# A change to a kernel

A Trainium2 kernel in raw Bass. Each change is traced through the code before it is run; then its result is given, and at the end why.

## The inputs

From the reference program:

~~~python
D_MODEL = 1024
BATCH = 1
SEQ = 256
DEPTH = 1
DEC_BATCH = 8
DEC_SEQ = 4
PAST_LEN = 2048
PAGE_SIZE = 128
D_MIX = D_MODEL
GLA_WIDTH = D_MIX // 2
GLA_HEADS = 4
GLA_DV = GLA_WIDTH // GLA_HEADS
GLA_KDIM = GLA_WIDTH // 2
GLA_DK = GLA_KDIM // GLA_HEADS
GLA_LOWRANK = 16
GLA_NORMALIZER = 16.0
HGRN_WIDTH = D_MIX - GLA_WIDTH
HGRN_EXPAND = 128
HGRN_HEADS = HGRN_WIDTH // HGRN_EXPAND
HGRN_DK = HGRN_EXPAND
HGRN_FDIM = HGRN_HEADS * HGRN_DK
HGRN_DV = HGRN_WIDTH // HGRN_HEADS
D_IN = 2 * GLA_KDIM + 2 * GLA_WIDTH + GLA_LOWRANK + 2 * HGRN_FDIM + 2 * HGRN_WIDTH
CHUNK = 64
N_EXPERTS = 32
TOP_K = 4
D_FF = D_MODEL
SWIGLU_LIMIT = 7.0
SWIGLU_ALPHA = 1.702
MOE_BLOCK = 128
PLE_DIM = 256
EPS = 1e-6
kernel_name = 'hymba_gla_hgrn2_moe_ple_step'
_drawn_inputs = setup_inputs
def setup_inputs(seed: int = 0) -> dict:
    key = jax.random.key(seed)
    ks = jax.random.split(key, 25)
    f32 = jnp.float32
    def nrm(k, shape, scale):
        return jax.random.normal(k, shape, f32) * scale
    return {
        'x_prompt': nrm(ks[0], (BATCH, SEQ, D_MODEL), 1.0),
        'x_sample': nrm(ks[1], (DEC_BATCH, DEC_SEQ, D_MODEL), 1.0),
        'p_prompt': nrm(ks[2], (DEPTH, BATCH, SEQ, PLE_DIM), 1.0),
        'p_sample': nrm(ks[3], (DEPTH, DEC_BATCH, DEC_SEQ, PLE_DIM), 1.0),
        'state_gla': nrm(ks[4], (DEPTH, DEC_BATCH, GLA_HEADS, GLA_DK, GLA_DV), 0.5),
        'state_hgrn': nrm(ks[5], (DEPTH, DEC_BATCH, HGRN_HEADS, HGRN_DK, HGRN_DV), 0.5),
        'g_mix': 1.0 + nrm(ks[6], (DEPTH, D_MODEL), 0.1),
        'w_in': nrm(ks[7], (DEPTH, D_MODEL, D_IN), D_MODEL ** -0.5),
        'w_gk2': nrm(ks[8], (DEPTH, GLA_LOWRANK, GLA_KDIM), GLA_LOWRANK ** -0.5),
        'b_gk2': nrm(ks[9], (DEPTH, GLA_KDIM), 0.1),
        'gn_gla': 1.0 + nrm(ks[10], (DEPTH, GLA_DV), 0.1),
        'lb_logits': nrm(ks[11], (DEPTH + 1, HGRN_FDIM), 0.1),
        'gn_hgrn': 1.0 + nrm(ks[12], (DEPTH, HGRN_DV), 0.1),
        'w_out': nrm(ks[13], (DEPTH, D_MIX, D_MODEL), D_MIX ** -0.5),
        'g_ffn': 1.0 + nrm(ks[14], (DEPTH, D_MODEL), 0.1),
        'w_router': nrm(ks[15], (DEPTH, D_MODEL, N_EXPERTS), D_MODEL ** -0.5),
        'b_router': nrm(ks[16], (DEPTH, N_EXPERTS), 0.01),
        'w_gu': nrm(ks[17], (DEPTH, N_EXPERTS, D_MODEL, 2 * D_FF), D_MODEL ** -0.5),
        'b_gu': nrm(ks[18], (DEPTH, N_EXPERTS, 2 * D_FF), 0.02),
        'w_dn': nrm(ks[19], (DEPTH, N_EXPERTS, D_FF, D_MODEL), D_FF ** -0.5),
        'b_dn': nrm(ks[20], (DEPTH, N_EXPERTS, D_MODEL), 0.02),
        'g_ple': 1.0 + nrm(ks[21], (DEPTH, D_MODEL), 0.1),
        'w_ple_gate': nrm(ks[22], (DEPTH, D_MODEL, D_MODEL), D_MODEL ** -0.5),
        'w_ple_proj': nrm(ks[23], (DEPTH, PLE_DIM, D_MODEL), PLE_DIM ** -0.5),
        'g_final': 1.0 + nrm(ks[24], (D_MODEL,), 0.1),
    }
def setup_inputs(seed=0):
    import zlib
    import numpy as np
    out = dict(_drawn_inputs(seed))
    spreads = {}
    factors = {'b_gu': 6.013, 'b_dn': 6.925, 'g_ple': 3.56}
    for name, (base, spread) in spreads.items():
        noise = np.random.default_rng([zlib.crc32(name.encode()), seed]).standard_normal(out[name].shape)
        drawn = base * np.exp(spread * noise) if base else spread * noise
        out[name] = __import__('jax').numpy.asarray(drawn.astype(out[name].dtype))
    for name, factor in factors.items():
        out[name] = (out[name] * factor).astype(out[name].dtype)
    return out
~~~

## The kernel

This version passes the check below. Parts that the changes do not touch are left out, as marked.

~~~python
from contextlib import ExitStack
import concourse.bass as bass
from concourse import mybir
F32 = mybir.dt.float32
I32 = mybir.dt.int32
U32 = mybir.dt.uint32
ALU = mybir.AluOpType
ACT = mybir.ActivationFunctionType
AX_X = mybir.AxisListType.X
P = 128
BANK = 512
EPS = 1e-6
SLOTS = 64
SWIGLU_LIMIT = 7.0
SWIGLU_ALPHA = 1.702
GLA_NORMALIZER = 16.0
CHUNK = 64
class Links:
    def __init__(self, eng, sem, base=0):
        self.eng, self.sem, self.base, self.n = eng, sem, base, 0
    def add(self, ins):
        self.n += 1
        ins.then_inc(self.sem, 1)
    def wait(self):
        self.eng.wait_ge(self.sem, self.base + self.n)
def build(nc, io, out):
    D = io["x_prompt"].shape[2]
    L = io["x_prompt"].shape[1]
    SB, SL = io["x_sample"].shape[:2]
    S = SB * SL
    T = L + S
    E = io["w_router"].shape[2]
    FF = io["w_dn"].shape[2]
    PLE = io["w_ple_proj"].shape[1]
    GH, GK, GV = io["state_gla"].shape[2:]
    HH, HK, HV = io["state_hgrn"].shape[2:]
    RANK = io["w_gk2"].shape[1]
    KD = D // P
    KF = FF // P
    TT = L // P
    NT = TT + 1
    NCH = L // CHUNK
    PAIRS = GH * GK // P
    HEADS = GH + HH
    KU = PAIRS + HH
    TOPK = 4
    BLOCKS = -(-T // SLOTS)
    assert GV == HV == HK == P and GK * 2 == P and L == TT * P and S <= 32 and BANK >= T
    tiles = [(t * P, P) for t in range(TT)] + [(L, S)]
    G = 4
# ... lines 51 to 59 left out
    NG = len(group_cols)
    Z_Q1, Z_K1, Z_Q2, Z_F2, Z_V, Z_I2, Z_G1, Z_G2 = 0, 2, 4, 8, 12, 16, 20, 24
    NZ = NG * G
    WSLOTS = 4
    UNITS = KD + KF // 2
    UCOLS = 2 * FF
    assert 2 * FF == 2 * D
    with ExitStack() as ctx:
        def sb(name, shape, dt=F32):
            return ctx.enter_context(nc.sbuf_tensor(name, shape, dt))
        def sem(name):
            return ctx.enter_context(nc.semaphore(name))
        ring = sb("ring", [P, UNITS * UCOLS])
        at = [0]
        def carve(*dims):
            n = 1
            for d in dims:
                n *= d
            v = ring[:, at[0]:at[0] + n]
            at[0] += n
            if len(dims) == 1:
                return v
            names = "abcd"[:len(dims)]
            return v.rearrange("p (" + " ".join(names) + ") -> p " + " ".join(names),
                               **{k: d for k, d in zip(names, dims)})
# ... lines 85 to 109 left out
        bc = KD * SLOTS
        xrow, xsel, gbuf, ubuf, sbuf, hid, hidT, yrow = (blk[:, i * bc:(i + 1) * bc] for i in range(8))
        assert 8 * bc <= WSLOTS * KD * P and KF == KD and bc == BANK == D // 2 == FF // 2
        tok = sb("tok", [P, NT, D])
        hT = sb("hT", [P, KD, T])
        aT = sb("aT", [P, KD, T])
        acc = sb("acc", [P, KD, T])
        s0 = sb("s0", [P, 2, SB, P])
        vmask = sb("vmask", [32, 2, SB, P])
        rinv = sb("rinv", [P, T])
        lnbuf = sb("lnbuf", [P, T])
        ident = sb("ident", [P, P])
        ones = sb("ones", [P, P])
        upper = sb("upper", [P, P])
# ... lines 124 to 127 left out
        seqmask = sb("seqmask", [32, SB])
        iota_i = ring[:, 0:BLOCKS * SLOTS].bitcast(I32)
        iota1 = sb("iota1", [P, BLOCKS * SLOTS])
        eps = sb("eps", [P, 1])
        NV = 4 * KD + PAIRS + 2 * HH + 2
        vec_rows = sb("vec_rows", [NV, P])
        vecT = sb("vecT", [P, NV])
        V_MIX, V_FFN, V_PLE, V_FIN, V_BGK = 0, KD, 2 * KD, 3 * KD, 4 * KD
        V_LB = V_BGK + PAIRS
        V_GN = V_LB + 2 * HH
# ... lines 138 to 144 left out
        bgu = sb("bgu", [P, 2 * FF])
        ehot = sb("ehot", [P, SLOTS])
        pT = sb("pT", [P, PLE // P, T])
        w_pp = sb("w_pp", [P, PLE // P, D])
# ... lines 149 to 160 left out
        cnt_i = sb("cnt_i", [1, E + 1], I32)
        sel = sb("sel", [P, NT, SLOTS])
        selg = sb("selg", [P, NT, 2, SLOTS])
        selT = sb("selT", [P, T])
        gateT = sb("gateT", [E, T])
        ps = ctx.enter_context(nc.psum_tensor("ps", [P, 8, BANK], F32))
# ... lines 167 to 250 left out
        sel_ready = sem("sel_ready")
        selg_ready = sem("selg_ready")
        xs_done = sem("xs_done")
        xs_copied = sem("xs_copied")
        gate_ready = sem("gate_ready")
        sigm_ready = sem("sigm_ready")
        hid_ready = sem("hid_ready")
        xsT_done = sem("xsT_done")
        xsel_copied = sem("xsel_copied")
        hT_done = sem("hT_done")
        hT_copied = sem("hT_copied")
        yr_copied = sem("yr_copied")
        st_done = sem("st_done")
        st_copied = sem("st_copied")
        cb_done = sem("cb_done")
        acc_added = sem("acc_added")
        moe_chain = sem("moe_chain")
        pg_loaded = sem("pg_loaded")
        pg_done = sem("pg_done")
        pg_sig = sem("pg_sig")
        pg_used = sem("pg_used")
        out_done = sem("out_done")
        out_copied = sem("out_copied")
        out_stored = sem("out_stored")
        block = ctx.enter_context(nc.Block())
        def unit_src(e, c):
            if c < KD:
                return io["w_gu"][0, e, c * P:(c + 1) * P, :]
            c = 2 * (c - KD)
            return io["w_dn"][0, e, c * P:(c + 2) * P, :].rearrange("(c p) n -> p c n", p=P)
        def unit_dst(c):
            v = ring[:, c * UCOLS:(c + 1) * UCOLS]
            return v if c < KD else v.rearrange("p (c n) -> p c n", c=2)
        def overflow_blocks(eng, body):
            n = eng.alloc_register(f"blocks_{eng.engine.name}")
            eng.reg_mov(n, E)
            eng.wait_ge(cnt_ready, 1)
            most = eng.value_load(cnt_i[0:1, E:E + 1], min_val=0, max_val=T)
            with eng.If(most > SLOTS):
                with eng.Fori(0, E) as e:
                    c = eng.value_load(cnt_i[0:1, bass.ds(e, 1)], min_val=0, max_val=T)
                    with eng.Fori(1, BLOCKS) as j:
                        with eng.If(c > j * SLOTS):
                            body(eng.snap(n, min_val=E, max_val=E * BLOCKS), e, j)
                            eng.reg_add(n, n, 1)
            return eng.snap(n, min_val=E, max_val=E * BLOCKS)
        @block.sync
# ... lines 298 to 300 left out
            def load_cols(i):
                w, c0 = cols[i]
                if i >= WSLOTS:
                    last = i - WSLOTS
                    if last < NZ:
                        sp.wait_ge(z_done, last + 1)
                    else:
                        sp.wait_ge(h_done, last - NZ + 1)
                sp.dma_start(wst[:, i % WSLOTS], w[0, :, c0:c0 + P].rearrange("(c p) n -> p c n", p=P)) \
                    .then_inc(w_loaded[i % WSLOTS], 16)
            def state_dram(gla, hgrn, u):
                if u < PAIRS:
                    return gla[0][:, 2 * u:2 * u + 2].rearrange("b h k v -> (h k) b v")
                return hgrn[0][:, u - PAIRS].rearrange("b k v -> k b v")
            def load_state(u):
                sp.dma_start(s0[:, u % 2], state_dram(io["state_gla"], io["state_hgrn"], u)).then_inc(s0_loaded[u % 2], 16)
# ... lines 317 to 339 left out
            def load_block(n, e, j):
                for c in range(UNITS):
                    sp.wait_ge(u_used, n * UNITS + (c + 1 - UNITS))
                    sp.dma_start(unit_dst(c), unit_src(e, c)).then_inc(u_loaded[c], 16)
# ... lines 344 to 357 left out
        def _(pool):
            lk = Links(pool, pool_link)
            lk.add(pool.memset(ident[:], 0.0))
            lk.add(pool.memset(ones[:], 1.0))
            lk.add(pool.memset(reset[:], 1.0))
# ... lines 363 to 365 left out
            lk.add(pool.memset(bgu[:], 0.0))
            lk.add(pool.iota(iota_i, pattern=[[1, BLOCKS * SLOTS]], base=1, channel_multiplier=0))
            lk.wait()
            pool.affine_select(out=ident[:], in_=ident[:], compare_op=ALU.not_equal, fill=1.0, base=0,
                               pattern=[[-1, P]], channel_multiplier=1).then_inc(consts_ready, 1)
            pool.dma_start(bgu[0:E, :], io["b_gu"][0]).then_inc(bgu_loaded, 16)
# ... lines 372 to 394 left out
            pool.memset(top8[:], 0.0).then_inc(consts_ready, 1)
            pool.memset(selT[:], 0.0).then_inc(st_copied, 1)
            pool.wait_ge(qk_ready, 1)
            pool.memset(att, 0.0).then_inc(att_zeroed, 1)
# ... lines 399 to 406 left out
            pool.wait_ge(h_done, KD)
            pool.memset(yrow, 0.0).then_inc(yr_copied, 1)
        @block.scalar
        def _(act):
# ... lines 411 to 427 left out
            for c in range(0, KD, 2):
                act.wait_ge(xT_done, c + 1)
                act.copy(hT[:, c, :], ps[:, c, 0:T]).then_inc(xT_copied_a, 1)
            def inv_rms(k, src, sqbuf):
                act.activation(sqbuf, src, ACT.Square).then_inc(sq_ready, 1)
                act.wait_ge(ss_ready, k + 1)
                lk.add(act.activation(lnbuf[:], ps[:, 7, 0:T], ACT.Ln, bias=eps[:, 0:1], scale=1.0 / D))
                lk.wait()
                act.activation(rinv[:], lnbuf[:], ACT.Exp, scale=-0.5).then_inc(rinv_ready, 1)
            act.wait_ge(xT_copied_v, KD // 2)
            act.wait_ge(xT_copied_a, KD // 2)
            act.wait_ge(consts_ready, 11)
            inv_rms(0, hT[:], acc[:])
            act.wait_ge(lb_ready, 1)
            act.activation(lbt[:, 1:3], lbt[:, 1:3], ACT.Exp).then_inc(lb_exp, 1)
            act.wait_ge(r1_done, 1)
            act.copy(r1T[:], ps[0:RANK, 7, 0:T]).then_inc(r1_copied, 1)
            act.wait_ge(gs_bias, 1)
            lk.add(act.activation(gs[:, 2], gs[:, 1], ACT.Exp, scale=-1.0))
            lk.wait()
            act.activation(gs[:, 2], gs[:, 2], ACT.Ln, bias=ones[:, 0:1], scale=1.0).then_inc(gs_exp, 1)
            def copy_groups(g0, g1):
                with act.Fori(g0, g1) as g:
                    for j in range(G):
                        act.wait_ge(z_done, g * G + (j + 1))
                        act.copy(z[:, bass.ds(g * G + j, 1), :], ps[:, j:j + 1, 0:T]).then_inc(z_copied, 1)
            copy_groups(0, 3)
            act.wait_ge(z_copied, 3 * G)
# ... lines 456 to 471 left out
            act.wait_ge(z_copied, 7 * G)
            act.activation(acc[:, 0:G, :], z[:, Z_G1:Z_G1 + G, :], ACT.Sigmoid).then_inc(sig_ready, 1)
            act.activation(z[:, Z_G2:Z_G2 + G, :], z[:, Z_G2:Z_G2 + G, :], ACT.Sigmoid).then_inc(sig_ready, 1)
            def head_rinv(h):
                act.wait_ge(oss_ready, h + 1)
                if h:
                    act.wait_ge(orinv_ready, h)
                lk.add(act.activation(lnbuf[:], ps[:, 2 + h % 2, 0:T], ACT.Ln, bias=eps[:, 0:1], scale=1.0 / P))
                lk.wait()
                act.activation(aT[:, h, :], lnbuf[:], ACT.Exp, scale=-0.5).then_inc(orinv_ready, 1)
            for h in range(HEADS):
                act.wait_ge(o_done, h + 1)
                act.copy(o_raw[:, h, :], ps[:, h % 2, 0:T]).then_inc(o_copied, 1)
                act.activation(aT[:, h, :], ps[:, h % 2, 0:T], ACT.Square).then_inc(osq_ready, 1)
                if h >= 2:
                    head_rinv(h - 2)
            for h in range(HEADS - 2, HEADS):
                head_rinv(h)
            act.wait_ge(h_ready, KD)
            inv_rms(1, hT[:], tok[:, :, :].rearrange("p t d -> p (t d)")[:, 0:KD * T].rearrange("p (c t) -> p c t", t=T))
            act.wait_ge(ss_ready, 2)
            for t, (t0, n) in enumerate(tiles):
                act.wait_ge(xn_done, t + 1)
                act.copy(tok[0:n, t, :], ps[0:n, 2 * t:2 * t + 2, :].rearrange("p b n -> p (b n)")).then_inc(xn_copied, 1)
            act.wait_ge(pk_ready, 1)
            act.activation(pk[:], pk[:], ACT.Exp).then_inc(pk_exp, 1)
            act.wait_ge(gateT_done, 1)
            act.copy(gateT[:], ps[0:E, 6, 0:T]).then_inc(gateT_copied, 1)
            for c in range(KD):
                act.wait_ge(bd_done, c + 1)
                act.copy(acc[:, c, :], ps[:, c % 2, 0:T]).then_inc(acc_ready, 1)
            def expert(n, e, j):
                act.wait_ge(xs_done, n + 1)
                act.copy(xrow, ps[:, 2, :]).then_inc(xs_copied, 1)
                act.wait_ge(xsT_done, n + 1)
                act.copy(xsel, ps[:, 3, :]).then_inc(xsel_copied, 1)
                act.wait_ge(st_done, n + 1)
                act.copy(selT[:], ps[:, 2, 0:T]).then_inc(st_copied, 1)
                act.wait_ge(gate_ready, n + 1)
                act.activation(sbuf, gbuf, ACT.Sigmoid, scale=SWIGLU_ALPHA).then_inc(sigm_ready, 1)
                act.wait_ge(hT_done, n + 1)
                act.copy(hidT, ps[:, 4, :]).then_inc(hT_copied, 1)
                act.wait_ge(u_used, n * UNITS + UNITS)
                act.copy(yrow, ps[:, 5, :]).then_inc(yr_copied, 1)
            act.wait_ge(st_copied, 1)
            act.wait_ge(yr_copied, 1)
            with act.Fori(0, E) as e:
                expert(e, e, 0)
            overflow_blocks(act, expert)
            act.wait_ge(h_ready, KD + 1)
            inv_rms(2, hT[:], acc[:])
            for c in range(KD):
                act.wait_ge(pg_done, c + 1)
                act.activation(acc[:, c, :], ps[:, c % 4, 0:T], ACT.Sigmoid).then_inc(pg_sig, 1)
            act.wait_ge(h_ready, KD + 2)
            inv_rms(3, hT[:], acc[:])
            for t, (t0, n) in enumerate(tiles):
                act.wait_ge(out_done, t + 1)
                act.copy(tok[0:n, t, :], ps[0:n, 2 * t:2 * t + 2, :].rearrange("p b n -> p (b n)")).then_inc(out_copied, 1)
        @block.tensor
        def _(pe):
            def mm(o, lhsT, rhs, start, stop):
                return pe.matmul(o, lhsT, rhs, start=start, stop=stop, skip_group_check=True)
            pe.wait_ge(consts_ready, 2)
            pe.wait_ge(x_loaded, 32)
            for c in range(KD):
                for t, (t0, n) in enumerate(tiles):
                    ins = pe.transpose(ps[:, c, t0:t0 + n], tok[0:n, t, c * P:(c + 1) * P], ident[0:n, 0:n])
                ins.then_inc(xT_done, 1)
            pe.wait_ge(vec_loaded, 16 * 8)
            pe.wait_ge(xT_copied_a, 1)
            pe.transpose(ps[:, 0, 0:NV], vec_rows[:], ident[0:NV, 0:NV]).then_inc(vec_done, 1)
            def sums(k, sqbuf):
                pe.wait_ge(sq_ready, k + 1)
                for c in range(KD):
                    ins = mm(ps[:, 7, 0:T], ones[:], sqbuf[:, c, :], c == 0, c == KD - 1)
                ins.then_inc(ss_ready, 1)
            sums(0, acc)
            pe.wait_ge(r1w_loaded, 32)
            pe.wait_ge(norm_ready, KD)
            pe.wait_ge(rinv_ready, 1)
            for c in range(KD):
                ins = mm(ps[0:RANK, 7, 0:T], r1w[:, c, :], aT[:, c, :], c == 0, c == KD - 1)
            ins.then_inc(r1_done, 1)
            pe.wait_ge(r1_copied, 1)
            pe.wait_ge(xT_copied_v, KD // 2)
            for u in range(PAIRS):
                ins = mm(ps[:, 5 + u, 0:T], gk2[:, u * P:(u + 1) * P], r1T[:], True, True)
            ins.then_inc(gs_done, 1)
            pe.wait_ge(vec_copied, 1)
            def project(g, first=False):
                for j in range(G):
                    pe.wait_ge(w_loaded[j], 16 * (g + 1))
                    if not first:
                        pe.wait_ge(z_copied, g * G + (j + 1 - G))
                    for c in range(KD):
                        ins = mm(ps[:, j, 0:T], wst[:, j, c, :], aT[:, c, :], c == 0, c == KD - 1)
                    ins.then_inc(z_done, 1)
            project(0, first=True)
            with pe.Fori(1, NG) as g:
                project(g)
# ... lines 573 to 575 left out
            for c in range(PLE // P):
                for t, (t0, n) in enumerate(tiles):
                    ins = pe.transpose(ps[:, 6 + c, t0:t0 + n], p_tok[0:n, t, c * P:(c + 1) * P], ident[0:n, 0:n])
            ins.then_inc(pT_done, 1)
            pe.wait_ge(v_ready, 1)
            pe.wait_ge(z_copied, NZ)
            pe.wait_ge(pT_copied, 1)
            for t, (t0, n) in enumerate(tiles):
                for c in range(HEADS):
                    ins = pe.transpose(ps[0:n, 2 * t + c // 4, (c % 4) * P:(c % 4 + 1) * P], z[:, Z_V + c, t0:t0 + n], ident[:])
                ins.then_inc(vt_done, 1)
            pe.wait_ge(qk_ready, 1)
            for t, (t0, n) in enumerate(tiles):
                pe.wait_ge(v_copied, t + 1)
                for u in range(KU):
                    ins = pe.transpose(ps[0:n, 2 * t + u // 4, (u % 4) * P:(u % 4 + 1) * P], e_end[:, u, t0:t0 + n], ident[:])
                ins.then_inc(ke_done, 1)
            pe.wait_ge(ke_copied, 1)
            for h in range(HEADS):
# ... lines 595 to 598 left out
                q = qr_pad[:, u, h % 2, :] if h < GH else e_q[:, u, :]
                for t, (t0, n) in enumerate(tiles):
                    ins = mm(ps[0:n, b, t0:t0 + n], e_k[:, u, t0:t0 + n], q[:, t0:t0 + n], True, True)
                ins.then_inc(att_done, 1)
            k = 0
            for u in range(KU):
                heads = 2 if u < PAIRS else 1
                v0 = 2 * u * P if u < PAIRS else (GH + u - PAIRS) * P
                for n0 in range(0, NCH, 2):
                    if k >= 4:
                        pe.wait_ge(s_copied_u, k - 3)
                    for n in (n0, n0 + 1):
                        ins = mm(ps[:, 4 + k % 4, (n - n0) * 2 * P:(n - n0) * 2 * P + heads * P],
                                 kend_tok[:, n // 2, n % 2, u * P:(u + 1) * P], tok[:, n // 2, v0:v0 + heads * P], True, True)
                    ins.then_inc(u_done, 1)
                    k += 1
            def head_sums(h):
                pe.wait_ge(osq_ready, h + 1)
                if h >= 2:
                    pe.wait_ge(orinv_ready, h - 1)
                mm(ps[:, 2 + h % 2, 0:T], ones[:], aT[:, h, :], True, True).then_inc(oss_ready, 1)
            pe.wait_ge(s_ready, 1)
            for h in range(HEADS):
# ... lines 622 to 628 left out
                if h < GH and h % 2 == 0 or h >= GH:
                    pe.wait_ge(s0_loaded[u % 2], 16 * (u // 2 + 1))
                for t, (t0, n) in enumerate(tiles):
                    mm(ps[:, b, t0:t0 + n], tok[0:n, t, h * P:(h + 1) * P], att[0:n, h, t0:t0 + n], t == 0, False)
                for n in range(1, NCH):
                    mm(ps[:, b, n * CHUNK:(n + 1) * CHUNK], s_hist[:, u, n - 1, :], qb[:, n * CHUNK:(n + 1) * CHUNK], False, False)
                for s in range(SB):
                    c0 = L + s * SL
                    ins = mm(ps[:, b, c0:c0 + SL], s0[:, u % 2, s, :], qb[:, c0:c0 + SL], False, s == SB - 1)
                ins.then_inc(o_done, 1)
                pe.wait_ge(vm_ready, h + 1)
                if h >= 2:
                    pe.wait_ge(su_used, h - 1)
                for half in range(2):
                    ins = mm(ps[:, 4 + 2 * (h % 2) + half, :], kend_smp[0:S, u * P:(u + 1) * P],
                             vmask[0:S, h % 2, half * 4:half * 4 + 4, :].rearrange("p b v -> p (b v)"), True, True)
                ins.then_inc(su_done, 1)
                if h >= 1:
                    head_sums(h - 1)
            head_sums(HEADS - 1)
            for c in range(KD):
# ... lines 650 to 656 left out
                for h in range(HEADS):
                    ins = mm(ps[:, 4 + c % 4, 0:T], wst[:, i % WSLOTS, h, :], acc[:, h, :], h == 0, h == HEADS - 1)
                ins.then_inc(h_done, 1)
            pe.wait_ge(h_ready, KD)
            sums(1, tok[:, :, :].rearrange("p t d -> p (t d)")[:, 0:KD * T].rearrange("p (c t) -> p c t", t=T))
            pe.wait_ge(norm_ready, 2 * KD)
            for t, (t0, n) in enumerate(tiles):
                for c in range(KD):
                    ins = mm(ps[0:n, 6, t * E:(t + 1) * E], aT[:, c, t0:t0 + n], w_rt[:, c, :], c == 0, c == KD - 1)
            ins.then_inc(lg_done, 1)
            for t, (t0, n) in enumerate(tiles):
                for c in range(KD):
                    ins = pe.transpose(ps[0:n, 2 * t + c // 4, (c % 4) * P:(c % 4 + 1) * P], aT[:, c, t0:t0 + n], ident[:])
                ins.then_inc(xn_done, 1)
            pe.wait_ge(memb_ready, 1)
            for t, (t0, n) in enumerate(tiles):
                for s in range(t + 1):
                    m = tiles[s][1]
                    lhs = upper[0:m, 0:n] if s == t else ones[0:m, 0:n]
                    mm(ps[0:n, 7, t * E:(t + 1) * E], lhs, memb[0:m, s, :], s == 0, s == t)
            for s, (_, m) in enumerate(tiles):
                ins = mm(ps[0:1, 7, NT * E:(NT + 1) * E], ones[0:m, 0:1], memb[0:m, s, :], s == 0, s == NT - 1)
            ins.then_inc(rank_done, 1)
            pe.wait_ge(xn_copied, NT)
            pe.wait_ge(cnt_ready, 1)
            pe.wait_ge(gate_done, 1)
            for t, (t0, n) in enumerate(tiles):
                ins = pe.transpose(ps[0:E, 6, t0:t0 + n], gate_e[0:n, t, :], ident[0:n, 0:n])
            ins.then_inc(gateT_done, 1)
            pe.wait_ge(gateT_copied, 1)
            pe.wait_ge(bdn_loaded, 16)
            for c in range(KD):
                if c >= 2:
                    pe.wait_ge(acc_ready, c - 1)
                mm(ps[:, c % 2, 0:T], b_dn[:, c * P:(c + 1) * P], gateT[:], True, True).then_inc(bd_done, 1)
            pe.wait_ge(acc_ready, KD)
            pe.wait_ge(bgu_loaded, 16)
            def combine(n):
                pe.wait_ge(st_copied, n + 1)
                pe.wait_ge(yr_copied, n + 1)
                for c in range(KD // 2):
                    for half in range(2):
                        if c:
                            pe.wait_ge(acc_added, n * KD + (2 * c + half - 1))
                        r = slice(half * SLOTS, (half + 1) * SLOTS)
                        mm(ps[:, 6 + half, 0:T], yrow[r, c * P:(c + 1) * P], selT[r, :], True, True).then_inc(cb_done, 1)
            def halves(bank, lhsT, rhs0, rhs1, start, stop):
                mm(ps[0:SLOTS, bank, :], lhsT, rhs0, start, stop)
                return mm(ps[SLOTS:P, bank, :], lhsT, rhs1, start, stop)
            def expert(n, e, j):
                pe.wait_ge(sel_ready, n + 1)
                pe.wait_ge(st_copied, n + 1)
                for t, (t0, m) in enumerate(tiles):
                    ins = halves(2, sel[0:m, t, :], tok[0:m, t, 0:D // 2], tok[0:m, t, D // 2:D], t == 0, t == NT - 1)
                ins.then_inc(xs_done, 1)
                for b in range(2):
                    halves(b, ehot[:], bgu[:, b * FF:b * FF + BANK], bgu[:, b * FF + BANK:(b + 1) * FF], True, False)
                pe.wait_ge(xs_copied, n + 1)
                for c in range(KD // 2):
                    ins = pe.transpose(ps[:, 3, c * P:(c + 1) * P], xrow[:, c * P:(c + 1) * P], ident[:])
                ins.then_inc(xsT_done, 1)
                combine(n)
                pe.wait_ge(selg_ready, n + 1)
                for t, (t0, m) in enumerate(tiles):
                    ins = pe.transpose(ps[:, 2, t0:t0 + m], selg[0:m, t, :, :].rearrange("p a s -> p (a s)"), ident[0:m, 0:m])
                ins.then_inc(st_done, 1)
                pe.wait_ge(xsel_copied, n + 1)
                for c in range(KD):
                    x0 = (c % (KD // 2)) * P + (c // (KD // 2)) * SLOTS
                    pe.wait_ge(u_loaded[c], n * 16 + 16)
                    for b in range(2):
                        w0 = c * UCOLS + b * FF
                        ins = halves(b, xsel[:, x0:x0 + SLOTS], ring[:, w0:w0 + BANK], ring[:, w0 + BANK:w0 + FF],
                                     False, c == KD - 1)
                    ins.then_inc(u_used, 1)
                pe.wait_ge(hid_ready, n + 1)
                for c in range(KF // 2):
                    ins = pe.transpose(ps[:, 4, c * P:(c + 1) * P], hid[:, c * P:(c + 1) * P], ident[:])
                ins.then_inc(hT_done, 1)
                pe.wait_ge(hT_copied, n + 1)
                for c in range(KF // 2):
                    pe.wait_ge(u_loaded[KD + c], n * 16 + 16)
                    for k in range(2):
                        kc = 2 * c + k
                        x0 = (kc % (KF // 2)) * P + (kc // (KF // 2)) * SLOTS
                        w0 = (KD + c) * UCOLS + k * D
                        ins = halves(5, hidT[:, x0:x0 + SLOTS], ring[:, w0:w0 + BANK], ring[:, w0 + BANK:w0 + D],
                                     kc == 0, kc == KF - 1)
                    ins.then_inc(u_used, 1)
            with pe.Fori(0, E) as e:
                expert(e, e, 0)
            n = overflow_blocks(pe, expert)
            combine(n)
            pe.wait_ge(h_ready, KD + 1)
            sums(2, acc)
            pe.wait_ge(norm_ready, 3 * KD)
            pe.wait_ge(pg_loaded, 16 * (KD // 2))
            for c in range(KD):
                b = c % 4
                if c >= 4:
                    pe.wait_ge(pg_used, c - 3)
                    pe.wait_ge(pg_sig, c - 3)
                for k in range(PLE // P):
                    mm(ps[:, 4 + b, 0:T], w_pp[:, k, c * P:(c + 1) * P], pT[:, k, :], k == 0,
                       k == PLE // P - 1)
                for k in range(KD):
                    ins = mm(ps[:, b, 0:T], ring[:, k * D + c * P:k * D + (c + 1) * P], aT[:, k, :], k == 0, k == KD - 1)
                ins.then_inc(pg_done, 1)
            pe.wait_ge(h_ready, KD + 2)
            sums(3, acc)
            pe.wait_ge(norm_ready, 4 * KD)
            for t, (t0, n) in enumerate(tiles):
                for c in range(KD):
                    ins = pe.transpose(ps[0:n, 2 * t + c // 4, (c % 4) * P:(c % 4 + 1) * P], aT[:, c, t0:t0 + n], ident[:])
                ins.then_inc(out_done, 1)
        @block.vector
        def _(dve):
# ... lines 774 to 780 left out
            def apply_norm(k, g0):
                dve.wait_ge(rinv_ready, k + 1)
                for c in range(KD):
                    dve.scalar_tensor_tensor(aT[:, c, :], hT[:, c, :], vecT[:, g0 + c:g0 + c + 1], rinv[:],
                                             ALU.mult, ALU.mult).then_inc(norm_ready, 1)
# ... lines 786 to 826 left out
            def by_chunk(a):
                return ((a[:, :, 0:L].rearrange("p u (n c) -> p u n c", c=CHUNK), NCH, CHUNK),
                        (a[:, :, L:T].rearrange("p u (n c) -> p u n c", c=SL), SB, SL))
# ... lines 830 to 840 left out
            ins.then_inc(d3_ready, 1)
            for half in range(2):
                r = slice(half * GK, (half + 1) * GK)
                for pad, ex in ((qr_pad, e_q), (qb_pad, e_b)):
                    lk.add(dve.scalar_tensor_tensor(pad[r, :, half, :], z[r, Z_Q1:Z_Q1 + PAIRS, :], float(GK) ** -0.5,
                                                    ex[r, 0:PAIRS, :], ALU.mult, ALU.mult))
            lk.wait()
# ... lines 848 to 855 left out
            dve.tensor_copy(pT[:], ps[:, 6:8, 0:T]).then_inc(pT_copied, 1)
            for t, (t0, n) in enumerate(tiles):
                dve.wait_ge(vt_done, t + 1)
                dve.tensor_copy(tok[0:n, t, :], ps[0:n, 2 * t:2 * t + 2, :].rearrange("p b n -> p (b n)")).then_inc(v_copied, 1)
            dve.wait_ge(att_zeroed, 2)
            for t, (t0, n) in enumerate(tiles):
                dve.wait_ge(ke_done, t + 1)
                src = ps[:, 2 * t:2 * t + 2, :].rearrange("p b n -> p (b n)")[:, 0:KU * P]
                if t < TT:
                    for half in range(2):
                        r = slice(half * CHUNK, (half + 1) * CHUNK)
                        dve.tensor_copy(kend_tok[r, t, half, :], src[r])
                else:
                    dve.tensor_copy(kend_smp[0:S, :], src[0:S]).then_inc(ke_copied, 1)
# ... lines 870 to 876 left out
            for u in range(KU):
                parts = [(slice(0, GK), 0), (slice(GK, P), P)] if u < PAIRS else [(slice(0, P), 0)]
                for n0 in range(0, NCH, 2):
                    dve.wait_ge(u_done, k + 1)
# ... lines 881 to 895 left out
            g1 = z[:, Z_G1:Z_G1 + GH, :]
            lk.add(dve.tensor_tensor(g1, g1, acc[:, 0:GH, :], ALU.mult))
            def sample_state(h):
                u = h // 2 if h < GH else h - GH + PAIRS
                st = s0[:, u % 2]
                dve.wait_ge(o_done, 2 * u + 2 if h < GH else h + 1)
                if h >= GH or h % 2 == 0:
                    lk.add(dve.tensor_tensor(st, st, dec[:, u, NCH:NCH + SB].unsqueeze(2).to_broadcast([P, SB, P]), ALU.mult))
                    lk.wait()
                r = slice((h % 2) * GK, (h % 2 + 1) * GK) if h < GH else slice(0, P)
                dve.wait_ge(su_done, h + 1)
                b = 4 + 2 * (h % 2)
                src = ps[r, b:b + 2, :].rearrange("p b (s v) -> p (b s) v", v=P)
                dve.tensor_tensor(st[r], st[r], src, ALU.add).then_inc(su_used, 1)
            def head_norm(h):
                dve.wait_ge(orinv_ready, h + 1)
                dve.wait_ge(o_copied, h + 1)
                gn = vecT[:, V_GN + (h >= GH):V_GN + (h >= GH) + 1]
                lk.add(dve.scalar_tensor_tensor(o_raw[:, h, :], o_raw[:, h, :], gn, aT[:, h, :], ALU.mult, ALU.mult))
                lk.wait()
                dve.tensor_tensor(acc[:, h, :], o_raw[:, h, :], z[:, Z_G1 + h, :], ALU.mult).then_inc(o_ready, 1)
            for h in range(HEADS):
                if h % 2 == 1 or h >= GH:
# ... lines 919 to 929 left out
            dve.wait_ge(lg_done, 1)
            for t, (t0, n) in enumerate(tiles):
                lk.add(dve.tensor_tensor(logit[0:n, t, :], ps[0:n, 6, t * E:(t + 1) * E], b_rt[0:n, :], ALU.add))
            lk.wait()
            for t, (t0, n) in enumerate(tiles):
                lk.add(dve.max(top8[0:n, t, :], logit[0:n, t, :]))
            lk.wait()
            for t, (t0, n) in enumerate(tiles):
                lk.add(dve.max_index(idx8[0:n, t, :], top8[0:n, t, :], logit[0:n, t, :]))
            dve.tensor_tensor(pk[:], top8[:, :, 0:TOPK], top8[:, :, 0:1].to_broadcast([P, NT, TOPK]), ALU.subtract) \
# ... lines 940 to 947 left out
            dve.tensor_reduce(memb[:], onehot[:].rearrange("p t k e -> p t e k"), AX_X, ALU.add).then_inc(memb_ready, 1)
            dve.wait_ge(pk_exp, 1)
            lk.add(dve.tensor_reduce(psum_k[:, :, 0:1], pk[:], AX_X, ALU.add))
            lk.wait()
            lk.add(dve.reciprocal(psum_k[:, :, 1:2], psum_k[:, :, 0:1]))
            lk.wait()
            lk.add(dve.tensor_tensor(pk[:], pk[:], psum_k[:, :, 1:2].to_broadcast([P, NT, TOPK]), ALU.mult))
            lk.wait()
            lk.add(dve.tensor_tensor(gated[:].rearrange("p t k e -> p (t k) e"), onehot[:].rearrange("p t k e -> p (t k) e"),
                                     pk[:].rearrange("p t k -> p (t k)").unsqueeze(2).to_broadcast([P, NT * TOPK, E]), ALU.mult))
            lk.wait()
            dve.tensor_reduce(gate_e[:], gated[:].rearrange("p t k e -> p t e k"), AX_X, ALU.add).then_inc(gate_done, 1)
            dve.wait_ge(rank_done, 1)
            for t, (t0, n) in enumerate(tiles):
                lk.add(dve.scalar_tensor_tensor(rankp[0:n, t, :], ps[0:n, 7, t * E:(t + 1) * E], 1.0, memb[0:n, t, :],
                                                ALU.add, ALU.mult))
            lk.add(dve.tensor_copy(cnt_f[:, 0:E], ps[0:1, 7, NT * E:(NT + 1) * E]))
            lk.wait()
            lk.add(dve.tensor_reduce(cnt_f[:, E:E + 1], cnt_f[:, 0:E], AX_X, ALU.max))
            lk.wait()
            dve.tensor_copy(cnt_i[:], cnt_f[:]).then_inc(cnt_ready, 1)
            def add_combined(n):
                for c in range(KD // 2):
                    for half in range(2):
                        dve.wait_ge(cb_done, n * KD + (2 * c + half + 1))
                        a = acc[:, half * (KD // 2) + c, :]
                        dve.tensor_tensor(a, a, ps[:, 6 + half, 0:T], ALU.add).then_inc(acc_added, 1)
            LINKS = 4
            def expert(n, e, j):
                bk = Links(dve, moe_chain, n * LINKS)
                slot = iota1[:, 0:SLOTS] if isinstance(j, int) else iota1[:, bass.ds(j * SLOTS, SLOTS)]
                parts = ((0, TT, P), (TT, NT, S))
                for a, b, m in parts:
                    bk.add(dve.tensor_tensor(sel[0:m, a:b, :], slot[0:m].unsqueeze(1).to_broadcast([m, b - a, SLOTS]),
                                             rankp[0:m, a:b, bass.ds(e, 1)].to_broadcast([m, b - a, SLOTS]), ALU.is_equal))
                bk.wait()
                dve.tensor_copy(ehot[:], ident[:, bass.ds(e, 1)].to_broadcast([P, SLOTS])).then_inc(sel_ready, 1)
                for a, b, m in parts:
                    ins = dve.tensor_tensor(selg[0:m, a:b], sel[0:m, a:b, :].unsqueeze(2).to_broadcast([m, b - a, 2, SLOTS]),
                                            gate_e[0:m, a:b, bass.ds(e, 1)].unsqueeze(2).to_broadcast([m, b - a, 2, SLOTS]),
                                            ALU.mult)
                ins.then_inc(selg_ready, 1)
                add_combined(n)
                dve.wait_ge(u_used, n * UNITS + KD)
                dve.tensor_scalar(gbuf, ps[:, 0, :], SWIGLU_LIMIT, None, ALU.min).then_inc(gate_ready, 1)
                bk.add(dve.tensor_scalar(ubuf, ps[:, 1, :], -SWIGLU_LIMIT, SWIGLU_LIMIT, ALU.max, ALU.min))
                bk.wait()
                bk.add(dve.scalar_tensor_tensor(ubuf, ubuf, 1.0, gbuf, ALU.add, ALU.mult))
                bk.wait()
                dve.wait_ge(sigm_ready, n + 1)
                dve.tensor_tensor(hid, ubuf, sbuf, ALU.mult).then_inc(hid_ready, 1)
                dve.wait_ge(st_done, n + 1)
                assert bk.n == LINKS
            dve.wait_ge(bgu_loaded, 16)
            dve.wait_ge(acc_ready, KD)
            with dve.Fori(0, E) as e:
                expert(e, e, 0)
            n = overflow_blocks(dve, expert)
            add_combined(n)
            dve.wait_ge(acc_added, n * KD + KD)
            dve.tensor_tensor(hT[:], hT[:], acc[:], ALU.add).then_inc(h_ready, 1)
            dve.wait_ge(h_ready, KD + 1)
            apply_norm(2, V_PLE)
            for c in range(KD):
                dve.wait_ge(pg_sig, c + 1)
                b = c % 4
                dve.tensor_tensor(acc[:, c, :], acc[:, c, :], ps[:, 4 + b, 0:T], ALU.mult).then_inc(pg_used, 1)
            dve.wait_ge(pg_used, KD)
            dve.tensor_tensor(hT[:], hT[:], acc[:], ALU.add).then_inc(h_ready, 1)
            dve.wait_ge(h_ready, KD + 2)
            apply_norm(3, V_FIN)
_INS = ["x_prompt", "x_sample", "p_prompt", "p_sample", "state_gla", "state_hgrn", "g_mix", "w_in", "w_gk2", "b_gk2",
        "gn_gla", "lb_logits", "gn_hgrn", "w_out", "g_ffn", "w_router", "b_router", "w_gu", "b_gu", "w_dn", "b_dn",
        "g_ple", "w_ple_gate", "w_ple_proj", "g_final"]
def kernel(**inputs):
    import numpy as np
    import concourse.bacc as bacc
    from concourse.bass_utils import run_bass_kernel_spmd
    nc = bacc.Bacc("TRN2", target_bir_lowering=False, num_devices=1)
    arrays, io = {}, {}
    for name in _INS:
        a = np.ascontiguousarray(inputs[name])
        arrays[f"in_{name}"] = a
        io[name] = nc.dram_tensor(f"in_{name}", a.shape, mybir.dt.from_np(a.dtype), kind="ExternalInput").ap()
# ... lines 1032 to 1034 left out
    out = [nc.dram_tensor(f"out_{i}", tuple(s), F32, kind="ExternalOutput").ap() for i, s in enumerate(shapes)]
# ... lines 1036 to 1039 left out
~~~

## The check

Each version is built for the chip and then run in the instruction-level simulator with its race detector on. The run must end, and the outputs must be finite and agree with the reference within bounds. A version can fail by a data race, a semaphore race, a deadlock, NaN or inf, wrong values, a read of memory that it has not written, or a refusal by the build. The simulator fills memory that was never written with NaN and refuses most reads of bytes that still belong to an earlier tile.

## Change 1, to the kernel above

~~~diff
--- before.py
+++ after.py
@@ -273,6 +273,7 @@
         out_copied = sem("out_copied")
         out_stored = sem("out_stored")
         block = ctx.enter_context(nc.Block())
+        CB_BANKS = (6, 6, 2, 6)
         def unit_src(e, c):
             if c < KD:
                 return io["w_gu"][0, e, c * P:(c + 1) * P, :]
@@ -505,12 +506,12 @@
                 act.copy(xrow, ps[:, 2, :]).then_inc(xs_copied, 1)
                 act.wait_ge(xsT_done, n + 1)
                 act.copy(xsel, ps[:, 3, :]).then_inc(xsel_copied, 1)
-                act.wait_ge(st_done, n + 1)
-                act.copy(selT[:], ps[:, 2, 0:T]).then_inc(st_copied, 1)
                 act.wait_ge(gate_ready, n + 1)
                 act.activation(sbuf, gbuf, ACT.Sigmoid, scale=SWIGLU_ALPHA).then_inc(sigm_ready, 1)
                 act.wait_ge(hT_done, n + 1)
                 act.copy(hidT, ps[:, 4, :]).then_inc(hT_copied, 1)
+                act.wait_ge(st_done, n + 1)
+                act.copy(selT[:], ps[:, 4, 0:T]).then_inc(st_copied, 1)
                 act.wait_ge(u_used, n * UNITS + UNITS)
                 act.copy(yrow, ps[:, 5, :]).then_inc(yr_copied, 1)
             act.wait_ge(st_copied, 1)
@@ -691,21 +692,21 @@
                 mm(ps[:, c % 2, 0:T], b_dn[:, c * P:(c + 1) * P], gateT[:], True, True).then_inc(bd_done, 1)
             pe.wait_ge(acc_ready, KD)
             pe.wait_ge(bgu_loaded, 16)
-            def combine(n):
-                pe.wait_ge(st_copied, n + 1)
-                pe.wait_ge(yr_copied, n + 1)
-                for c in range(KD // 2):
-                    for half in range(2):
-                        if c:
-                            pe.wait_ge(acc_added, n * KD + (2 * c + half - 1))
-                        r = slice(half * SLOTS, (half + 1) * SLOTS)
-                        mm(ps[:, 6 + half, 0:T], yrow[r, c * P:(c + 1) * P], selT[r, :], True, True).then_inc(cb_done, 1)
+            def combine(n, c):
+                if c == 0:
+                    pe.wait_ge(st_copied, n + 1)
+                    pe.wait_ge(yr_copied, n + 1)
+                elif c != 2:
+                    pe.wait_ge(acc_added, n * (KD // 2) + (c + 1) // 2)
+                for half in range(2):
+                    r = slice(half * SLOTS, (half + 1) * SLOTS)
+                    ins = mm(ps[:, CB_BANKS[c] + half, 0:T], yrow[r, c * P:(c + 1) * P], selT[r, :], True, True)
+                ins.then_inc(cb_done, 1)
             def halves(bank, lhsT, rhs0, rhs1, start, stop):
                 mm(ps[0:SLOTS, bank, :], lhsT, rhs0, start, stop)
                 return mm(ps[SLOTS:P, bank, :], lhsT, rhs1, start, stop)
             def expert(n, e, j):
                 pe.wait_ge(sel_ready, n + 1)
-                pe.wait_ge(st_copied, n + 1)
                 for t, (t0, m) in enumerate(tiles):
                     ins = halves(2, sel[0:m, t, :], tok[0:m, t, 0:D // 2], tok[0:m, t, D // 2:D], t == 0, t == NT - 1)
                 ins.then_inc(xs_done, 1)
@@ -715,11 +716,7 @@
                 for c in range(KD // 2):
                     ins = pe.transpose(ps[:, 3, c * P:(c + 1) * P], xrow[:, c * P:(c + 1) * P], ident[:])
                 ins.then_inc(xsT_done, 1)
-                combine(n)
-                pe.wait_ge(selg_ready, n + 1)
-                for t, (t0, m) in enumerate(tiles):
-                    ins = pe.transpose(ps[:, 2, t0:t0 + m], selg[0:m, t, :, :].rearrange("p a s -> p (a s)"), ident[0:m, 0:m])
-                ins.then_inc(st_done, 1)
+                combine(n, 0)
                 pe.wait_ge(xsel_copied, n + 1)
                 for c in range(KD):
                     x0 = (c % (KD // 2)) * P + (c // (KD // 2)) * SLOTS
@@ -729,6 +726,8 @@
                         ins = halves(b, xsel[:, x0:x0 + SLOTS], ring[:, w0:w0 + BANK], ring[:, w0 + BANK:w0 + FF],
                                      False, c == KD - 1)
                     ins.then_inc(u_used, 1)
+                combine(n, 1)
+                combine(n, 2)
                 pe.wait_ge(hid_ready, n + 1)
                 for c in range(KF // 2):
                     ins = pe.transpose(ps[:, 4, c * P:(c + 1) * P], hid[:, c * P:(c + 1) * P], ident[:])
@@ -743,10 +742,19 @@
                         ins = halves(5, hidT[:, x0:x0 + SLOTS], ring[:, w0:w0 + BANK], ring[:, w0 + BANK:w0 + D],
                                      kc == 0, kc == KF - 1)
                     ins.then_inc(u_used, 1)
+                    if c == 0:
+                        combine(n, 3)
+                    if c == 1:
+                        pe.wait_ge(selg_ready, n + 1)
+                        for t, (t0, m) in enumerate(tiles):
+                            ins = pe.transpose(ps[:, 4, t0:t0 + m], selg[0:m, t, :, :].rearrange("p a s -> p (a s)"),
+                                               ident[0:m, 0:m])
+                        ins.then_inc(st_done, 1)
             with pe.Fori(0, E) as e:
                 expert(e, e, 0)
             n = overflow_blocks(pe, expert)
-            combine(n)
+            for c in range(KD // 2):
+                combine(n, c)
             pe.wait_ge(h_ready, KD + 1)
             sums(2, acc)
             pe.wait_ge(norm_ready, 3 * KD)
@@ -966,12 +974,11 @@
             lk.add(dve.tensor_reduce(cnt_f[:, E:E + 1], cnt_f[:, 0:E], AX_X, ALU.max))
             lk.wait()
             dve.tensor_copy(cnt_i[:], cnt_f[:]).then_inc(cnt_ready, 1)
-            def add_combined(n):
-                for c in range(KD // 2):
-                    for half in range(2):
-                        dve.wait_ge(cb_done, n * KD + (2 * c + half + 1))
-                        a = acc[:, half * (KD // 2) + c, :]
-                        dve.tensor_tensor(a, a, ps[:, 6 + half, 0:T], ALU.add).then_inc(acc_added, 1)
+            def add_combined(n, c):
+                b = CB_BANKS[c]
+                dve.wait_ge(cb_done, n * (KD // 2) + (c + 1))
+                a = acc[:, c:KD:KD // 2, :]
+                dve.tensor_tensor(a, a, ps[:, b:b + 2, 0:T], ALU.add).then_inc(acc_added, 1)
             LINKS = 4
             def expert(n, e, j):
                 bk = Links(dve, moe_chain, n * LINKS)
@@ -982,12 +989,12 @@
                                              rankp[0:m, a:b, bass.ds(e, 1)].to_broadcast([m, b - a, SLOTS]), ALU.is_equal))
                 bk.wait()
                 dve.tensor_copy(ehot[:], ident[:, bass.ds(e, 1)].to_broadcast([P, SLOTS])).then_inc(sel_ready, 1)
+                add_combined(n, 0)
                 for a, b, m in parts:
                     ins = dve.tensor_tensor(selg[0:m, a:b], sel[0:m, a:b, :].unsqueeze(2).to_broadcast([m, b - a, 2, SLOTS]),
                                             gate_e[0:m, a:b, bass.ds(e, 1)].unsqueeze(2).to_broadcast([m, b - a, 2, SLOTS]),
                                             ALU.mult)
                 ins.then_inc(selg_ready, 1)
-                add_combined(n)
                 dve.wait_ge(u_used, n * UNITS + KD)
                 dve.tensor_scalar(gbuf, ps[:, 0, :], SWIGLU_LIMIT, None, ALU.min).then_inc(gate_ready, 1)
                 bk.add(dve.tensor_scalar(ubuf, ps[:, 1, :], -SWIGLU_LIMIT, SWIGLU_LIMIT, ALU.max, ALU.min))
@@ -996,15 +1003,19 @@
                 bk.wait()
                 dve.wait_ge(sigm_ready, n + 1)
                 dve.tensor_tensor(hid, ubuf, sbuf, ALU.mult).then_inc(hid_ready, 1)
-                dve.wait_ge(st_done, n + 1)
+                for c in range(1, KD // 2):
+                    add_combined(n, c)
+                dve.wait_ge(selg_ready, n + 1)
+                dve.wait_ge(acc_added, n * (KD // 2) + KD // 2)
                 assert bk.n == LINKS
             dve.wait_ge(bgu_loaded, 16)
             dve.wait_ge(acc_ready, KD)
             with dve.Fori(0, E) as e:
                 expert(e, e, 0)
             n = overflow_blocks(dve, expert)
-            add_combined(n)
-            dve.wait_ge(acc_added, n * KD + KD)
+            for c in range(KD // 2):
+                add_combined(n, c)
+            dve.wait_ge(acc_added, n * (KD // 2) + KD // 2)
             dve.tensor_tensor(hT[:], hT[:], acc[:], ALU.add).then_inc(h_ready, 1)
             dve.wait_ge(h_ready, KD + 1)
             apply_norm(2, V_PLE)
~~~

### Trace

**Step 1. The hunks.**
- `CB_BANKS = (6, 6, 2, 6)`: piece c of the combine uses banks 6/7, 6/7, 2/3, 6/7.
- ACT `expert`: the `selT` copy moves after the `hidT` copy and reads bank 4 instead of bank 2.
- PE `combine(n, c)`: one piece per call, one `cb_done` per piece (4 per block instead of 8), and new `acc_added` waits.
- PE `expert`: the `st_copied` wait at the top goes. Piece 0 stays early, pieces 1 and 2 follow the gate/up matmuls, and piece 3 follows down unit 0. The `selg` transposes go to bank 4 after down unit 1.
- PE tail: four `combine(n, c)` calls.
- DVE `add_combined(n, c)`: one add over two banks and `acc[:, c:KD:KD // 2, :]`. Piece 0 precedes `selg`, pieces 1 to 3 follow `hid`. The `st_done` wait goes, and waits on `selg_ready` and `acc_added` come at the end.
- DVE tail: four adds, then a wait for `n * 4 + 4`.

Sizes: KD = KF = 8, UNITS = 12, T = 288, E = 32, NT = 3.

**Step 2. Indices and operands of the add.** For c = 0 the slice 0:8:4 gives rows 0 and 4; for c = 3, rows 3 and 7. The old form used `half * 4 + c`, the same pairs. `ps[:, b:b + 2, 0:T]` is [128, 2, 288], matching `a`. One input is PSUM and one SBUF, within the Trainium skill's PSUM page limit of one PSUM tensor input for VectorE. Each matmul writes 288 fp32 columns in one bank, under 512. The two halves read different row tiles but write different banks, so that page's row-tile hazard is absent. `cb_done` sits only on the second half; the TensorE page states matmuls complete in program order, so the increment covers both.

**Step 3. Counts and progress.** Block 0: `st_copied` and `yr_copied` are 1 from Pool, so piece 0 runs and `cb_done` = 1. DVE waits for 1, adds, and `acc_added` = 1. PE finishes units 0 to 7 (`u_used` = 8), then piece 1 waits for `acc_added` 0 + 1. Piece 2 has no wait, and `cb_done` = 3. DVE needs `u_used` 8, makes `hid`, then adds 1, 2 and 3. PE's piece 3 waits for `acc_added` 2, given by add 1, which follows `hid_ready`. ACT copies `hidT` before it waits on `st_done`, and PE needs `hT_copied` before down unit 0, so no cycle arises. At block 17 the piece 3 wait is 70 and DVE's closing wait is 72. After block 31 it is 128. Is any trip short of an increment? Each block yields four on both sides, so no.

**Step 4. Bank 4 and `selT`.** `selg` overwrites bank 4 after `pe.wait_ge(hT_copied, n + 1)`, so the `hidT` read is over. The next `hid` transposes follow `combine(n + 1, 0)`, which waits for `st_copied` n + 2, so the `selT` copy is over too. `selT` itself is overwritten after `st_done`, which PE raises after piece 3, its last reader. `yrow` is overwritten after `u_used` n·12 + 12, likewise after piece 3.

**Step 5. The removed waits.** DVE's `st_done` wait protected `selg`. Now `add_combined(n + 1, 0)` stands before the next `selg` write and waits for a `cb_done` that PE issues after the earlier `selg` transposes; that closes it. PE's old `st_copied` wait protected bank 2, which no longer feeds `selT`. The readers of banks 2 and 3 before piece 2 are the `xrow` and `xsel` copies, both waited for by `xs_copied` and `xsel_copied`. The next block's bank 2 write follows `sel_ready`, raised after DVE's `acc_added` wait.

**Step 6. Banks 6/7 inside the loop.** Piece 1 waits for add 0, and piece 3 for add 1 (`(3 + 1) // 2` = 2). Piece 0 waits only on `st_copied` and `yr_copied`. Is the preceding block's add 3, which reads banks 6/7, over by then? In `expert(n)`, `pe.wait_ge(sel_ready, n + 1)` comes first. DVE raises that value only after `dve.wait_ge(acc_added, ...)` ended block n − 1 at n·4. For n = 1 that is `acc_added` >= 4 before `sel_ready` 2. Inside the loop the order therefore comes through `sel_ready`.

**Step 7. Banks 6/7 at the tail.** After `n = overflow_blocks(pe, expert)`, PE calls `combine(n, 0)` with no `sel_ready` wait in front. Without overflow n = 32, so the waits are `st_copied` >= 33 and `yr_copied` >= 33. What gives those values? ACT's `selT` copy after `st_done` 32, and its `yrow` copy after `u_used` 384; both follow PE's own progress. The last DVE increments that PE waited for in block 31 are `hid_ready` 32, `acc_added` 31·4 + 2 = 126, and `selg_ready` 32. Add 2 and add 3 raise 127 and 128, and neither is waited for.

So `add_combined(31, 3)`, reading `ps[:, 6:8, 0:T]`, and the tail's matmuls into `ps[:, 6, 0:T]` and `ps[:, 7, 0:T]` have no semaphore path between them. Does ACT carry one? Its last wait on DVE in the block is `gate_ready`, before add 1. Does `overflow_blocks` carry one? It waits on `cnt_ready` 1, long satisfied, and loads registers on its own engine. `h_ready` KD + 1 comes only after the tail combine.

The old code was ordered here: all adds of a block preceded its `hid_ready`, which PE waits for. Moving adds 1 to 3 behind `hid` removed that path, and the added wait in `combine` skips c = 0.

**Step 8. Remaining tail pieces.** Tail piece 1 waits for `acc_added` 129, which covers everything older, so piece 2 on banks 2/3 is ordered behind add 2 of block 31. Piece 3 waits for 130. DVE's final wait is 132 before it reads `acc`. Only tail piece 0 is open. With overflow blocks n grows, and the same gap stands after the last one.

**Step 9. Does timing hide it?** After piece 3, PE still has down units 1 to 3, the `selg` transposes and ACT's `yrow` copy to await, so the add probably ends first in practice. That is distance in time, with no wait behind it. The PSUM page makes TensorE writing while VectorE reads one bank × quadrant a hardware error, and asks for a semaphore guard by bank. A detector that judges by semaphore order will report it; one that judged only by overlap in time could miss it.

**Step 10. Weighing.** The loop's counts, indices and buffer reuse close, and values should be right if execution reaches the end. The single fault is the tail's piece 0 writing banks 6/7, unordered against the last block's add 3. It is present on every path through the kernel. The forecast is a data race on PSUM banks 6/7 between PE and DVE.

Verdict before the run: it fails with a data race (chance of passing: 15 in 100).

### Result

The version failed with a data race.

~~~text
PsumBankConflict: PSUM bank conflict (core 0): PE WRITE(ps) and the earlier DVE READ(ps) both use PSUM bank 6, partitions 0-31, and nothing orders them: the earlier instruction is DVE instruction #606 and engine PE is only synchronized with DVE instructions through #604.
Prior Instruction I-2416 : DVE TensorTensor wait:S[cb_done]>=R[DVE_tmp_2404] out=[dt.float32@acc_set+864:[[2304, 128], [1152, 2], [1, 288]]] in=[dt.float32@acc_set+864:[[2304, 128], [1152, 2], [1, 288]], dt.float32@ps_set+3072:[[4096, 128], [512, 2], [1, 288]]] op=AluOpType.add  update:S[acc_added]++1
Current Instruction I-1844 :  PE Matmult wait:S[yr_copied]>=R[PE_tmp_1840] out=[dt.float32@ps_set+3072:[[4096, 128], [1, 288]]] in=[dt.float32@selT_set:[[288, 64], [1, 288]], dt.float32@wst_set+3584:[[4096, 64], [1, 128]]] start_tensor_calc=True stop_tensor_calc=True tile_size=(64, 128) tile_position=(0, 0) 
~~~

## Trying a fix

Step 7 found it: DVE #606 is I-2416, `acc_set+864` (rows 3 and 7), block 31's piece 3 add; I-1844 is the tail's piece 0 on bank 6. PE's knowledge ends at #604, the piece 1 add. Piece 0 needs `acc_added` at `n * (KD // 2)`.

~~~diff
--- before.py
+++ after.py
@@ -697,5 +697,5 @@
                     pe.wait_ge(st_copied, n + 1)
                     pe.wait_ge(yr_copied, n + 1)
-                elif c != 2:
+                if c != 2:
                     pe.wait_ge(acc_added, n * (KD // 2) + (c + 1) // 2)
                 for half in range(2):
~~~

Piece 0 now waits for `acc_added` n·4, which is 128 at the tail without overflow and covers add 3 of block 31. Inside the loop DVE reached that count before raising `sel_ready` n + 1, and block 0 waits for 0, so no deadlock arises. Later tail waits, 129 and 130, are unchanged. The remaining risk is a later fault hidden by the stop, likely only in left-out consumers after the tail. Chance of passing: 92 in 100.

The patched version passed the check.

The run confirms that piece 0's wait for `acc_added` at n·4 cures the race without a deadlock; the patched version was not run on a chip. Inside the loop the wait adds no order, since `sel_ready` n + 1 already follows that count. At the tail it gives up only the freedom of piece 0 to start before the last block's adds 2 and 3 end. All other parts of the change stay.

## Why change 1 failed

The Trainium skill's PSUM page asks for a semaphore guard by bank × quadrant, or more simply by bank, and calls a TensorE write during a VectorE read of one bank × quadrant a hardware error. Before the change every add of a block preceded `hid_ready`, for which PE waits, so the tail needed no guard of its own. The failing code leaves a chip open to the error; whether the two overlap there is not run.

The trace in hindsight. Step 7 decided it, and its values recount correctly: 126 reached, 127 and 128 not awaited. Step 6 rightly cleared the loop through `sel_ready`, and step 8 rightly left only tail piece 0 open: the patched version orders that piece and passes. The result settles step 9's doubt: the checker judges by semaphore order, as it names the DVE read as earlier yet unordered.

To carry over. When another engine's reads of a PSUM bank move behind the last semaphore the writing engine waits for, check the copy of the code after the loop separately: a wait at the top of the loop body does not order the tail behind reads that come later in the last trip.
